# A change to a kernel

A Trainium2 kernel in raw Bass for eight cores. Each change is traced through the code before it is run; then its result is given, and at the end why.

## The inputs

From the reference program:

~~~python
D_MODEL = 1024
BATCH = 8
SEQ = 8192
DEPTH = 1
DEC_BATCH = 32
DEC_SEQ = 2048
PAST_LEN = 128
MIX_WIDTH = D_MODEL
W_A = MIX_WIDTH // 2
W_B = MIX_WIDTH - W_A
HEAD_DIM = 64
N_HEADS_A = W_A // HEAD_DIM
N_HEADS_B = W_B // HEAD_DIM
CONV_A = 3
CONV_B = 31
RMS_EPS = 1e-6
LN_EPS = 1e-5
IN_COLS = 4 * W_A + 3 * W_B
SPLITS = (W_A, 2 * W_A, 3 * W_A, 4 * W_A, 4 * W_A + W_B, 4 * W_A + 2 * W_B)
kernel_name = "hybrid_gated_conv_conformer_encoder"
def setup_inputs(seed: int = 0) -> dict:
    key = jax.random.key(seed)
    ks = jax.random.split(key, 16)
    f32 = jnp.float32
    D = D_MODEL
    x_prompt = jax.random.normal(ks[0], (BATCH, SEQ, D), f32)
    x_sample = jax.random.normal(ks[1], (DEC_BATCH, DEC_SEQ, D), f32)
    c_prompt = jax.random.normal(ks[2], (BATCH, D), f32)
    c_sample = jax.random.normal(ks[3], (DEC_BATCH, D), f32)
    norm_g = 1.0 + 0.02 * jax.random.normal(ks[4], (DEPTH, D), f32)
    w_ada = jax.random.normal(ks[5], (DEPTH, D, 3 * D), f32) * (D ** -0.5)
    b_ada = 0.02 * jax.random.normal(ks[6], (DEPTH, 3 * D), f32)
    w_in = jax.random.normal(ks[7], (DEPTH, D, IN_COLS), f32) * (D ** -0.5)
    conv_a_w = jax.random.normal(ks[8], (DEPTH, CONV_A, W_A), f32) * (CONV_A ** -0.5)
    conv_b_w = jax.random.normal(ks[9], (DEPTH, CONV_B, W_B), f32) * (CONV_B ** -0.5)
    conv_b_b = 0.02 * jax.random.normal(ks[10], (DEPTH, W_B), f32)
    ln_g = 1.0 + 0.02 * jax.random.normal(ks[11], (DEPTH, W_B), f32)
    ln_b = 0.02 * jax.random.normal(ks[12], (DEPTH, W_B), f32)
    w_out = jax.random.normal(ks[13], (DEPTH, MIX_WIDTH, D), f32) * (MIX_WIDTH ** -0.5)
    final_g = 1.0 + 0.02 * jax.random.normal(ks[14], (D,), f32)
    return {"x_prompt": x_prompt, "x_sample": x_sample, "c_prompt": c_prompt, "c_sample": c_sample,
            "norm_g": norm_g, "w_ada": w_ada, "b_ada": b_ada, "w_in": w_in,
            "conv_a_w": conv_a_w, "conv_b_w": conv_b_w, "conv_b_b": conv_b_b,
            "ln_g": ln_g, "ln_b": ln_b, "w_out": w_out, "final_g": final_g}
~~~

## The kernel

This version passes the check below. Parts that the changes do not touch are left out, as marked.

~~~python
import contextlib
import numpy as np
import concourse.bass as bass
import concourse.mybir as mybir
from concourse.bass_utils import run_bass_kernel_spmd
F32 = mybir.dt.float32
BF16 = mybir.dt.bfloat16
AF = mybir.ActivationFunctionType
ALU = mybir.AluOpType
D = 1024
NT = 512
INC = 3584
KB = 31
KA = 3
NQ = 8
UW = NT + 32
XW = NT + 4 * (NQ - 1)
RMS_EPS = 1e-6
LN_EPS = 1e-5
N_CORES = 8
SEQ_TILES = (16, 4, 4, 4, 4)
XBN = 6
N_CONST = 23
def build_nc(seq_tiles=SEQ_TILES):
    nseq = len(seq_tiles)
    n = sum(seq_tiles)
    tile_seq, tile_first, tile_last = [], [], []
    for s, cnt in enumerate(seq_tiles):
        for t in range(cnt):
            tile_seq.append(s)
            tile_first.append(t == 0)
            tile_last.append(t == cnt - 1)
    nc = bass.Bass("TRN2", target_bir_lowering=False)
    x_d = nc.dram_tensor("x", [n * NT, D], F32, kind="ExternalInput").ap()
    cT_d = nc.dram_tensor("cT", [D, nseq], F32, kind="ExternalInput").ap()
    ng_d = nc.dram_tensor("ngT", [128, 8], F32, kind="ExternalInput").ap()
    wada_d = nc.dram_tensor("w_ada", [D, 3 * D], F32, kind="ExternalInput").ap()
    bada_d = nc.dram_tensor("b_ada", [1, 3 * D], F32, kind="ExternalInput").ap()
    badaT_d = nc.dram_tensor("badaT", [128, 16], F32, kind="ExternalInput").ap()
    win_d = nc.dram_tensor("w_in", [D, INC], F32, kind="ExternalInput").ap()
    cbk_d = nc.dram_tensor("cbk", [128, 12], F32, kind="ExternalInput").ap()
    ca_d = nc.dram_tensor("caT", [128, 4 * KA], F32, kind="ExternalInput").ap()
    wsel_d = nc.dram_tensor("wsel", [128, 4 * 4 * NQ], F32, kind="ExternalInput").ap()
    cbb_d = nc.dram_tensor("cbbT", [128, 4], F32, kind="ExternalInput").ap()
    lng_d = nc.dram_tensor("lngT", [128, 4], F32, kind="ExternalInput").ap()
    lnb_d = nc.dram_tensor("lnbT", [128, 4], F32, kind="ExternalInput").ap()
    wout_d = nc.dram_tensor("w_out", [D, D], F32, kind="ExternalInput").ap()
    fg_d = nc.dram_tensor("fg", [1, D], F32, kind="ExternalInput").ap()
    y_d = nc.dram_tensor("y", [n * NT, D], F32, kind="ExternalOutput").ap()
    gate_d = nc.dram_tensor("gate_scratch", [nseq, D], F32).ap()
    with contextlib.ExitStack() as st:
        def sb(name, shape, dt):
            return st.enter_context(nc.sbuf_tensor(name, shape, dt))
        def ps(name, shape, dt):
            return st.enter_context(nc.psum_tensor(name, shape, dt))
        def sem(name):
            return st.enter_context(nc.semaphore(name))
        w_in_sb = sb("w_in_sb", [128, 8, INC], BF16)
        w_out_sb = sb("w_out_sb", [128, 8, D], BF16)
        WC = sb("WC", [128, 4, 4, NQ, 32], BF16)
        Bm = sb("Bm", [128, 128], BF16)
        Bn = sb("Bn", [128, 128], BF16)
        ident = sb("ident", [128, 128], BF16)
        gsT = sb("gsT", [128, 8, nseq], F32)
        shT = sb("shT", [128, 8, nseq], F32)
        fg_bc = sb("fg_bc", [128, D], F32)
        hraw = sb("hraw", [128, 8, NT], BF16)
        xs = [sb("xs%d" % i, [128, D], BF16) for i in range(2)]
        xt = sb("xt", [128, 32, 128], BF16)
        hT = sb("hT", [128, 8, NT], BF16)
        yT = [sb("yT%d" % i, [128, 8, NT], BF16) for i in range(3)]
        u_sb = [sb("u%d" % i, [128, 4, UW], BF16) for i in range(2)]
        X = sb("X", [128, 4, 4, XW], BF16)
        t1_sb = [sb("t1%d" % i, [128, 4, NT + 2], BF16) for i in range(2)]
        sqb = [sb("sq%d" % i, [128, NT], BF16) for i in range(3)]
        xb = [sb("xb%d" % i, [128, D], F32) for i in range(XBN)]
        TA = [sb("TA%d" % i, [128, NT], F32) for i in range(2)]
        TC = sb("TC", [128, NT], F32)
        TR = [sb("TR%d" % i, [128, NT], F32) for i in range(2)]
        vec = sb("vec", [128, 86], F32)
        pb = [ps("pb%d" % i, [128, NT], F32) for i in range(8)]
        CB, RB = pb[0:4], pb[4:8]
        CB0, RB0 = pb[4:8], pb[0:4]
        zq = [t[:] for t in sqb] + [xs[1][:, 0:NT]]
        bgate = sqb[0][:].bitcast(F32)
        scT = sqb[1][:].bitcast(F32).rearrange("p (k s) -> p k s", k=8)
        wsel = sqb[2][:].bitcast(F32)[:, 0:16 * NQ].rearrange("p (j g q) -> p j g q", j=4, g=4)
        t1f = t1_sb[1][:].rearrange("p j n -> p (j n)").bitcast(F32)
        identf, Cm = t1f[:, 0:128], t1f[:, 128:256]
        cT_sb = t1f[:, 256:256 + 8 * nseq].rearrange("p (k s) -> p k s", k=8)
        thc = t1f[:, 320:320 + 8 * nseq].rearrange("p (k s) -> p k s", k=8)
        dg, ngT, cbb = t1f[:, 400:432], t1f[:, 432:440], t1f[:, 456:460]
        badaT = t1f[:, 440:456].rearrange("p (t k) -> p t k", t=2)
        mod_sb, gsb = TC, sqb[2][:].bitcast(F32)
        ones = vec[:, 0:8]
        mhalf = vec[:, 8:12]
        caT = vec[:, 12:24]
        cbk = vec[:, 24:36]
        lng = vec[:, 36:40]
        lnb = vec[:, 40:44]
        cbs = vec[:, 44:48]
        dmy = vec[:, 48:50]
        ssA = vec[:, 50:54]
        msA = vec[:, 54:58]
        rsA = vec[:, 58:62]
        ssE = vec[:, 62:70]
        msE = vec[:, 70:78]
        rsE = vec[:, 78:86]
        wst = [yT[1][:].rearrange("p k n -> p (k n)").bitcast(F32),
               yT[2][:].rearrange("p k n -> p (k n)").bitcast(F32),
               w_out_sb[:, 0:4, :].rearrange("p k n -> p (k n)").bitcast(F32),
               w_out_sb[:, 4:8, :].rearrange("p k n -> p (k n)").bitcast(F32)]
        Xv = X[:].rearrange("p j g n -> p (j g n)").bitcast(F32)
        hv = hraw[:].rearrange("p k n -> p (k n)").bitcast(F32)
        yv = [t[:].rearrange("p k n -> p (k n)").bitcast(F32) for t in yT]
        gate_bc = hv[:, 0:D]
        def stage_of(kc, f):
            slot = (f + 1) % 3
            if kc < 4:
                return Xv[:, kc * D:(kc + 1) * D]
            if kc in (4, 7):
                return hv[:, D:2 * D]
            return yv[slot][:, D:2 * D] if kc == 5 else yv[slot][:, 0:D]
        hTv = hT[:].rearrange("p k n -> p (k n)").bitcast(F32)
        xtv = xt[:].rearrange("p k n -> p (k n)").bitcast(F32)
        x4 = xt[:].rearrange("p k n -> p (k n)").rearrange("p (q n) -> p q n", q=4)
        xblk = xt[:].rearrange("p (k a) n -> p k a n", a=4)
        sq_junk = [t[:].bitcast(BF16) for t in TR]
        s_const, s_cst2 = sem("const_made"), sem("const_late")
        s_th0, s_sct0, s_sct, s_sctz = sem("tanh_c"), sem("silu_c_half"), sem("silu_c"), sem("silu_c_zero")
        s_ld = {k: sem("ld_" + k) for k in ("cT", "ngT", "badaT", "wsel", "cbb", "caT", "cbk", "lng", "lnb", "fg")}
        s_wa = [sem("w_ada%d" % i) for i in range(4)]
        s_ldb = sem("b_gate")
        s_wi = [[sem("w_in%d_%d" % (b, k)) for k in range(4)] for b in range(7)]
        s_mod, s_modc, s_modt, s_gs0, s_gs, s_gt, s_gg, s_gst = (sem("mod_mm"), sem("mod_copy"), sem("mod_tr"), sem("gs_part"), sem("gs_made"),
                                                                sem("gate_mm"), sem("gate_add"), sem("gate_stored"))
        s_cbm, s_cbs, s_cbk, s_wcd, s_wcp = sem("cb_mm"), sem("cbs_made"), sem("cbk_half"), sem("wc_dve"), sem("wc_pool")
        s_xl = [sem("x_loaded%d" % b) for b in range(XBN)]
        s_yst = [sem("y_stored%d" % b) for b in range(XBN)]
        s_xll, s_ysl = [sem("xlast%d" % i) for i in range(4)], [sem("ylast%d" % i) for i in range(4)]
        s_sa, s_ms, s_ra, s_xs = sem("a_square"), sem("a_ms"), sem("a_rs"), sem("xs_made")
        s_xt, s_hr = sem("blocks_turned"), sem("hraw_moved")
        s_tp, s_hT = sem("pe_transposed"), sem("hT_made")
        s_mg, s_mv, s_ma, s_mc, s_mzb, s_mza, s_mb = (sem("mm_g"), sem("mm_v"), sem("mm_a"), sem("mm_c"), sem("mm_zb"), sem("mm_za"), sem("mm_b"))
        s_th, s_ai, s_gb, s_sz = sem("tanh_g"), sem("a_copied"), sem("gb_made"), sem("silu_za")
        s_u, s_uh, s_t1, s_t1h, s_ga = sem("u_made"), sem("u_halo"), sem("t1_made"), sem("t1_halo"), sem("ga_made")
        s_xf, s_cl0, s_cl = sem("X_filled"), sem("conv_tail_part"), sem("conv_tail")
        s_cap, s_ca = sem("conv_a_part"), sem("yA_made")
        s_cv, s_zc, s_ct, s_sq, s_vr, s_ln, s_rs, s_nm, s_so, s_yb = (sem("conv_done"), sem("z_copied"), sem("centred"), sem("squared"), sem("var_done"),
                                                                     sem("ln_var"), sem("rstd"), sem("normed"), sem("silu_z"), sem("yB_made"))
        s_dd, s_ad, s_sf, s_me, s_re, s_fs = sem("out_mm"), sem("res_added"), sem("y_squared"), sem("y_ms"), sem("y_rs"), sem("y_scaled")
        s_gl, s_fl, s_wo = sem("gate_bc"), [sem("wout_stage%d" % k) for k in range(8)], sem("w_out_made")
        order = []
        for i in range(n + 2):
            if i == 0:
                order += [("a", 0, q) for q in range(4)] + [("a", 1, q) for q in range(4) if n > 1]
            elif i < n - 1:
                order += [("a", i + 1, q) for q in range(4)]
            if 2 <= i and i - 2 < n - 1:
                order += [("d", i - 2, q) for q in range(4)]
        slot_of = {k: (m % XBN, m // XBN) for m, k in enumerate(order)}
        stores_before, freed = {}, {}
        for m, (kind, i, q) in enumerate(order):
            b = m % XBN
            if m >= XBN:
                pk, pi, pq = order[m - XBN]
                freed[(kind, i, q)] = (s_xs, 4 * pi + pq + 1) if pk == "a" else (s_yst[b], 16 * (stores_before[(pk, pi, pq)] + 1))
            stores_before[(kind, i, q)] = sum(1 for m2 in range(b, m, XBN) if order[m2][0] == "d")
        folds = {i: tile_seq[i - 1] for i in range(1, n + 1) if tile_first[i - 1]}
        fold_no = {i: k for k, i in enumerate(sorted(folds))}
        mm_blocks = {"g": 5, "v": 4, "a": 0, "c": 2, "zb": 6, "za": 3, "b": 1}
        whole_a = {i - 1 for i in folds} | {n - 2}
        def var_bank(c, j):
            if c == 0:
                return RB[j]
            return RB[((1, 2, 3, 1) if c == n - 1 else (1, 3, 1, 3))[j]]
        def out_bank(d, g):
            if d == n - 1:
                return RB[g % 4]
            return RB[((0, 0, 2, 3, 0, 1, 2, 3) if d == n - 2 else (0, 2, 0, 2, 0, 1, 2, 3))[g]]
        def tensor_program(pe):
            def strips(bank, kc, rhs_of, width, done):
                for g in range(4):
                    m = pe.matmul(bank[32 * g:32 * g + 32, 0:width], lhsT=scT[:, kc, :], rhs=rhs_of(g),
                                  start=(kc == 0), stop=(kc == 7), tile_position=(0, 32 * g))
                m.then_inc(done, 1)
            def transposes(kc, bank, half=0):
                pt = bank[:].bitcast(BF16)[:, half * NT:half * NT + NT]
                for sub in range(4):
                    m = pe.transpose(out=pt[:, sub * 128:(sub + 1) * 128], in_=x4[:, sub, kc * 128:(kc + 1) * 128], identity=ident[:])
                m.then_inc(s_tp, 1)
            def block0(name, banks, done):
                blk = mm_blocks[name]
                for kc in range(8):
                    pe.wait_ge(s_wi[blk][kc // 2], 16)
                    if name == "g":
                        pe.wait_ge(s_hT, kc + 1)
                    for j in range(4):
                        m = pe.matmul(banks[j][:], lhsT=w_in_sb[:, kc, blk * NT + j * 128:blk * NT + j * 128 + 128], rhs=hT[:, kc, :],
                                      start=(kc == 0), stop=(kc == 7))
                        if kc == 7:
                            m.then_inc(done, 1)
            def group(name, i, j, bank, done):
                col = mm_blocks[name] * NT + j * 128
                for kc in range(8):
                    if name == "g" and j == 0:
                        pe.wait_ge(s_hT, 8 * i + kc + 1)
                    m = pe.matmul(bank[:], lhsT=w_in_sb[:, kc, col:col + 128], rhs=hT[:, kc, :], start=(kc == 0), stop=(kc == 7))
                m.then_inc(done, 1)
            def out_group(d, g):
                bank = out_bank(d, g)
                sub, h = g // 2, g % 2
                for kc in range(8):
                    if g == 0 and kc < 4:
                        pe.wait_ge(s_ca, 4 * d + kc + 1)
                    elif g == 0:
                        pe.wait_ge(s_yb, 4 * d + kc - 3)
                    m = pe.matmul(bank[:], lhsT=yT[d % 3][:, kc, sub * 128:(sub + 1) * 128], rhs=w_out_sb[:, kc, h * NT:(h + 1) * NT],
                                  start=(kc == 0), stop=(kc == 7))
                m.then_inc(s_dd, 1)
            def conv(c, j, begun):
                nq = NQ - 1 if begun else NQ
                if begun:
                    pe.wait_ge(s_cl, 4 * c + j + 1)
                else:
                    pe.wait_ge(s_so, 4 * (c - 1) + j + 1)
                for q in range(nq):
                    for g in range(4):
                        m = pe.matmul(CB[j][32 * g:32 * g + 32, :], lhsT=WC[:, j, g, q, :], rhs=X[:, j, g, 4 * q:4 * q + NT],
                                      start=(q == 0 and not begun), stop=(q == nq - 1), tile_position=(0, 32 * g), skip_group_check=begun)
                m.then_inc(s_cv, 1)
            def centre(c, j):
                pe.wait_ge(s_zc, 4 * c + j + 1)
                pe.matmul(CB[j][:], lhsT=Bn[:], rhs=zq[j], start=False, stop=True, skip_group_check=True).then_inc(s_ct, 1)
            def var(c, j):
                bank = var_bank(c, j)
                pe.wait_ge(s_sq, 4 * c + j + 1)
                pe.matmul(bank[:], lhsT=Bm[:], rhs=zq[j], start=True, stop=True).then_inc(s_vr, 1)
# ... lines 239 to 390 left out
            def a_square(i, q):
                b, k = slot_of[("a", i, q)]
                act.wait_ge(s_xl[b], 16 * (k + 1))
                if i >= 1:
                    act.wait_ge(s_ms, i)
                if i >= 3:
                    act.wait_ge(s_yb, 4 * (i - 3) + 3 + q % 2)
                if q >= 2:
                    act.wait_ge(s_sa, 4 * i + q - 1)
                elif i >= 1:
                    act.wait_ge(s_sa, 4 * i)
                act.activation(out=sq_junk[q % 2], in_=xb[b][:], func=AF.Square, accum_out=ssA[:, q:q + 1]).then_inc(s_sa, 1)
            def ln_out(c, j):
                act.wait_ge(s_nm, 4 * c + (3, 4, 3, 4)[j])
                if c == 0 and j == 0:
                    act.wait_ge(s_ld["lng"], 16)
                    act.wait_ge(s_ld["lnb"], 16)
                if j >= 2:
                    act.wait_ge(s_yb, 4 * c + j - 1)
                act.activation(out=TR[j % 2][:], in_=CB[j][:], func=AF.Silu, scale=lng[:, j:j + 1], bias=lnb[:, j:j + 1]).then_inc(s_so, 1)
            def fin_square(d, q):
                act.wait_ge(s_ad, 8 * d + 2 * q + 2)
                if d == n - 1:
                    src = (hTv, xtv)[q // 2][:, (q % 2) * D:(q % 2 + 1) * D]
                else:
                    src = xb[slot_of[("d", d, q)][0]][:]
                act.wait_ge(s_xt, 4 * (min(d + 3, n - 1) - 1))
                if 4 * d + q >= 1:
                    act.wait_ge(s_sf, 4 * d + q)
                e = (4 * d + q) % 8
                act.activation(out=xs[0][:], in_=src, func=AF.Square, accum_out=ssE[:, e:e + 1]).then_inc(s_sf, 1)
# ... lines 422 to 434 left out
            def square(c, j):
                act.wait_ge(s_ct, 4 * c + j + 1)
                act.activation(out=zq[j], in_=CB[j][:], func=AF.Square, bias=cbs[:, j:j + 1], scale=1.0).then_inc(s_sq, 1)
            def rstd(c, j):
                act.wait_ge(s_vr, 4 * c + j + 1)
                if j >= 2:
                    act.wait_ge(s_nm, 4 * c + j - 1)
                elif c >= 1:
                    act.wait_ge(s_yb, 4 * (c - 1) + j + 3)
                if j < 2:
                    act.wait_ge(s_sa, 4 * min(c + 3, n))
                vbank = var_bank(c, j)
                act.activation(out=TR[j % 2][:], in_=vbank[:], func=AF.Ln, bias=LN_EPS, scale=1.0).then_inc(s_ln, 1)
                act.wait_ge(s_ln, 4 * c + j + 1)
                act.activation(out=TR[j % 2][:], in_=TR[j % 2][:], func=AF.Exp, scale=-0.5).then_inc(s_rs, 1)
            def pre_table(func, col):
                act.activation(out=dmy[:, col:col + 1], in_=ones[:, 0:1], func=func)
# ... lines 452 to 521 left out
            def ms_a(i):
                dve.wait_ge(s_sa, 4 * i + 4)
                if i >= 1:
                    dve.wait_ge(s_ra, i)
                dve.tensor_scalar(out=msA, in0=ssA, scalar1=1.0 / D, scalar2=RMS_EPS, op0=ALU.mult, op1=ALU.add).then_inc(s_ms, 1)
            def halo(i, bufs, w, made, done):
                cur_, prv = bufs[i % 2], bufs[1 - i % 2]
                dve.wait_ge(made, 4 * i + 4)
                if tile_first[i]:
                    m = dve.memset(cur_[:, :, 0:w], 0.0)
                else:
                    dve.tensor_copy(out=prv[:, :, NT + w:NT + 2 * w], in_=cur_[:, :, w:2 * w])
                    m = dve.tensor_copy(out=cur_[:, :, 0:w], in_=prv[:, :, NT:NT + w])
                if tile_last[i]:
                    m = dve.memset(cur_[:, :, NT + w:NT + 2 * w], 0.0)
                m.then_inc(done, 1)
# ... lines 538 to 569 left out
            def norm(c, j):
                dve.wait_ge(s_rs, 4 * c + j + 1)
                dve.scalar_tensor_tensor(out=CB[j][:], in0=CB[j][:], scalar=cbs[:, j:j + 1], in1=TR[j % 2][:],
                                         op0=ALU.add, op1=ALU.mult).then_inc(s_nm, 1)
            def rows(d, q):
                if d == n - 1:
                    return (hTv, xtv)[q // 2][:, (q % 2) * D:(q % 2 + 1) * D]
                return xb[slot_of[("d", d, q)][0]][:]
            def add(d, g):
                q, h = g // 2, g % 2
                bank = out_bank(d, g)
                dve.wait_ge(s_dd, 8 * d + g + 1)
                if h == 0 and d == n - 1:
                    dve.wait_ge(s_xll[q], 16)
                elif h == 0:
                    b, k = slot_of[("d", d, q)]
                    dve.wait_ge(s_xl[b], 16 * (k + 1))
                r = rows(d, q)[:, h * NT:(h + 1) * NT]
                dve.tensor_tensor(out=r, in0=bank[:], in1=r, op=ALU.add).then_inc(s_ad, 1)
            def fin_ms(d, q):
                e = (4 * d + q) % 8
                dve.wait_ge(s_sf, 4 * d + q + 1)
                dve.tensor_scalar(out=msE[:, e:e + 1], in0=ssE[:, e:e + 1], scalar1=1.0 / D, scalar2=RMS_EPS, op0=ALU.mult, op1=ALU.add).then_inc(s_me, 1)
            def fin_scale(d, q):
                e = (4 * d + q) % 8
                dve.wait_ge(s_re, 4 * d + q + 1)
                if d == 0 and q == 0:
                    dve.wait_ge(s_ld["fg"], 16)
                r = rows(d, q)
                dve.scalar_tensor_tensor(out=r, in0=r, scalar=rsE[:, e:e + 1], in1=fg_bc[:], op0=ALU.mult, op1=ALU.mult).then_inc(s_fs, 1)
            def modulate(i):
                s = tile_seq[i]
                dve.wait_ge(s_mb, 4 * i)
                dve.wait_ge(s_hr, 256 * (i - 1))
                for kc in range(8):
                    dve.tensor_scalar(out=hT[:, kc, :].rearrange("p (t r s) -> p t r s", t=4, r=4),
                                      in0=hraw[:, kc, :].rearrange("p (r t s) -> p t r s", r=4, t=4), scalar1=gsT[:, kc, s:s + 1], scalar2=shT[:, kc, s:s + 1],
                                      op0=ALU.mult, op1=ALU.add).then_inc(s_hT, 1)
            def turn_blocks(i, q):
                if q == 0 and i == 2:
                    dve.wait_ge(s_tp, 16)
                elif q == 0:
                    dve.wait_ge(s_hr, 256 * (i - 2))
                dve.wait_ge(s_xs, 4 * i + q + 1)
                dve.transpose(out=xt[:, :, 32 * q:32 * q + 32], in_=xs[q % 2][:]).then_inc(s_xt, 1)
            def modulate_bank(i, kc, bank, half=0):
                s = tile_seq[i]
                dve.wait_ge(s_tp, kc + 1 if i == 0 else 8 * i + 2 * (kc // 2) + 2)
                dve.tensor_scalar(out=hT[:, kc, :], in0=bank[:].bitcast(BF16)[:, half * NT:half * NT + NT], scalar1=gsT[:, kc, s:s + 1], scalar2=shT[:, kc, s:s + 1],
                                  op0=ALU.mult, op1=ALU.add).then_inc(s_hT, 1)
# ... lines 620 to 750 left out
                        norm(c, 2)
                        norm(c, 3)
                        add(d, 2)
                        conv_a(c, 3)
                        add(d, 3)
                        add(d, 4)
                        add(d, 5)
                        fin_ms(d, 0)
                        add(d, 6)
                        fin_ms(d, 1)
                        fin_scale(d, 0)
                        add(d, 7)
                        fin_scale(d, 1)
                        fin_ms(d, 2)
                elif c >= n:
                    for g in range(8):
                        add(d, g)
                        if g in (3, 5, 7):
                            fin_ms(d, (g - 3) // 2)
                        elif g in (4, 6):
                            fin_scale(d, (g - 4) // 2)
                    fin_scale(d, 2)
                    fin_ms(d, 3)
                    fin_scale(d, 3)
        def gpsimd_program(pool):
            made = [0]
            def const(op):
                made[0] += 1
                op.then_inc(s_const, 1)
            def again():
                pool.wait_ge(s_const, made[0])
            def mk_ident(t):
                const(pool.memset(t, 0.0))
                again()
                const(pool.affine_select(out=t, in_=t, compare_op=ALU.not_equal, fill=1.0, base=0, pattern=[[-1, 128]], channel_multiplier=1))
            def mk_block(t, val, diag=None):
                const(pool.memset(t, val))
                again()
                const(pool.affine_select(out=t[:, 0:64], in_=t[:, 0:64], compare_op=ALU.is_ge, fill=0.0, base=63,
                                         pattern=[[0, 64]], channel_multiplier=-1))
                const(pool.affine_select(out=t[:, 64:128], in_=t[:, 64:128], compare_op=ALU.is_ge, fill=0.0, base=-64,
                                         pattern=[[0, 64]], channel_multiplier=1))
                if diag is not None:
                    again()
                    const(pool.affine_select(out=t, in_=t, compare_op=ALU.not_equal, fill=diag, base=0, pattern=[[-1, 128]], channel_multiplier=1))
            def load_w_in(blk):
                for k2 in range(4):
                    pool.dma_start(out=w_in_sb[:, 2 * k2:2 * k2 + 2, blk * NT:(blk + 1) * NT],
                                   in_=win_d[k2 * 256:(k2 + 1) * 256, blk * NT:(blk + 1) * NT].rearrange("(k p) n -> p k n", p=128)).then_inc(s_wi[blk][k2], 16)
            def rs_a(i):
                pool.wait_ge(s_ms, i + 1)
                if i >= 1:
                    pool.wait_ge(s_xs, 4 * i)
                pool.tensor_tensor(out=rsA, in0=msA, in1=mhalf, op=ALU.pow).then_inc(s_ra, 1)
                pool.wait_ge(s_ra, i + 1)
                if i == 1:
                    pool.wait_ge(s_tp, 8)
                elif i >= 4:
                    pool.wait_ge(s_sf, 4 * (i - 3))
                for q in range(4):
                    b, k = slot_of[("a", i, q)]
                    if i >= 2 and 4 * (i - 2) + q >= 2:
                        pool.wait_ge(s_xt, 4 * (i - 2) + q - 1)
                    if i >= 3 and q == 1:
                        pool.wait_ge(s_vr, 4 * (i - 2))
                    if q == 2 and i - 2 in folds:
                        product(i - 2, 7)
                    pool.tensor_scalar(out=x4[:, q, :] if i < 2 else xs[q % 2][:], in0=xb[b][:], scalar1=rsA[:, q:q + 1], scalar2=1.0, op0=ALU.mult, op1=ALU.mult).then_inc(s_xs, 1)
            def y_b(c, j):
                pool.wait_ge(s_so, 4 * c + j + 1)
                pool.wait_ge(s_gb, 4 * c + j + 1)
                pool.tensor_tensor(out=yT[c % 3][:, 4 + j, :], in0=TR[j % 2][:], in1=yT[c % 3][:, 4 + j, :], op=ALU.mult).then_inc(s_yb, 1)
            def fin_rs(d, q):
                e = (4 * d + q) % 8
                pool.wait_ge(s_me, 4 * d + q + 1)
                pool.tensor_tensor(out=rsE[:, e:e + 1], in0=msE[:, e:e + 1], in1=mhalf[:, 0:1], op=ALU.pow).then_inc(s_re, 1)
            def product(i, kc):
                pool.wait_ge(s_fl[kc], 16 * (fold_no[i] + 1))
                pool.tensor_tensor(out=w_out_sb[:, kc, :], in0=stage_of(kc, i), in1=gate_bc, op=ALU.mult).then_inc(s_wo, 1)
            pool.memset(scT, 0.0).then_inc(s_sctz, 1)
            mk_ident(ident[:])
            mk_ident(identf)
            mk_block(Cm, -1.0 / 64, diag=63.0 / 64)
            mk_block(Bm[:], 1.0 / 64)
            mk_block(Bn[:], -1.0 / 64)
            const(pool.memset(dg, 0.0))
            for k4 in range(4):
                again()
                const(pool.affine_select(out=dg, in_=dg, compare_op=ALU.not_equal, fill=0.5, base=-32 * k4, pattern=[[-1, 32]], channel_multiplier=1))
            for t in u_sb:
                const(pool.memset(t[:], 0.0))
            const(pool.memset(ones, 1.0))
            const(pool.memset(mhalf, -0.5))
            again()
            pool.wait_ge(s_wa[1], 32)
            load_w_in(5)
            rs_a(0)
            for blk in (4, 0, 2, 6, 3, 1):
                load_w_in(blk)
            for i in range(n + 2):
                cur, c, d = i < n, i - 1, i - 2
                if i - 1 in folds:
                    pool.wait_ge(s_gl, 16 * (fold_no[i - 1] + 1))
                    if d - 1 >= 0:
                        pool.wait_ge(s_dd, 8 * d)
                    product(i - 1, 4)
                for j in range(4):
                    if 2 <= i <= n:
                        y_b(i - 2, j)
                    if j == 1 and d >= 1:
                        fin_rs(d - 1, 3)
                    if i - 1 in folds:
                        product(i - 1, j)
                if i - 1 in folds:
                    product(i - 1, 5)
                    product(i - 1, 6)
                if i == 0:
                    pool.wait_ge(s_ld["wsel"], 16)
                    for j in (1, 3):
                        pool.tensor_tensor(out=WC[:, j].rearrange("p g q c -> p (g q) c"),
                                           in0=wsel[:, j].rearrange("p g q -> p (g q)").unsqueeze(2).to_broadcast([128, 4 * NQ, 32]),
                                           in1=dg.unsqueeze(1).to_broadcast([128, 4 * NQ, 32]), op=ALU.mult).then_inc(s_wcp, 1)
                if i + 1 < n:
                    rs_a(i + 1)
                elif i - 1 in folds:
                    product(i - 1, 7)
                if i == n:
                    for j in range(4):
                        y_b(c, j)
                if d >= 0:
                    fin_rs(d, 0)
                    fin_rs(d, 1)
                    fin_rs(d, 2)
                if c >= n:
                    fin_rs(d, 3)
        def sync_program(sp):
            def small(t, dram, key):
                sp.dma_start(out=t, in_=dram).then_inc(s_ld[key], 16)
            def x_load(kind, i, q):
                b, k = slot_of[(kind, i, q)]
                if (kind, i, q) in freed:
                    sp.wait_ge(*freed[(kind, i, q)])
                r = i * NT + q * 128
                sp.dma_start(out=xb[b][:], in_=x_d[r:r + 128, :]).then_inc(s_xl[b], 16)
            def x_fill(c):
                sp.wait_ge(s_uh, min(c + 2, n))
                if c >= 1:
                    sp.wait_ge(s_cv, 4 * c)
                if c in folds:
                    sp.wait_ge(s_wo, 8 * fold_no[c] + 5)
                u = u_sb[c % 2]
                for g in range(4):
                    for k4 in range(4):
                        sp.dma_start(out=X[32 * k4:32 * k4 + 32, :, g, :], in_=u[32 * g:32 * g + 32, :, k4:k4 + XW]).then_inc(s_xf, 16)
            def move_blocks(i):
                if i - 2 in folds:
                    sp.wait_ge(s_wo, 8 * (fold_no[i - 2] + 1))
                if i >= 3:
                    sp.wait_ge(s_hT, 8 * i)
                sp.wait_ge(s_xt, 4 * (i - 1))
                for r in range(4):
                    for a in range(4):
                        sp.dma_start(out=hraw[32 * a:32 * a + 32, :, 128 * r:128 * r + 128], in_=xblk[32 * r:32 * r + 32, :, a, :]).then_inc(s_hr, 16)
            def y_store(d, q):
                sp.wait_ge(s_fs, 4 * d + q + 1)
                r = d * NT + q * 128
                if d == n - 1:
                    sp.dma_start(out=y_d[r:r + 128, :], in_=(hTv, xtv)[q // 2][:, (q % 2) * D:(q % 2 + 1) * D]).then_inc(s_ysl[q], 16)
                else:
                    b, k = slot_of[("d", d, q)]
                    sp.dma_start(out=y_d[r:r + 128, :], in_=xb[b][:]).then_inc(s_yst[b], 16)
            def w_ada_load(m):
                if m >= 4:
                    sp.wait_ge(s_mod, min(m - 3, 8))
                buf = wst[m % 4]
                if m < 8:
                    sp.dma_start(out=buf, in_=wada_d[m * 128:(m + 1) * 128, 0:2 * D]).then_inc(s_wa[m % 4], 16)
                else:
                    sp.dma_start(out=buf.rearrange("p (k n) -> p k n", k=2),
                                 in_=wada_d[(m - 8) * 256:(m - 7) * 256, 2 * D:3 * D].rearrange("(k p) n -> p k n", p=128)).then_inc(s_wa[m % 4], 16)
            def fold_load(i, kc):
                sp.dma_start(out=stage_of(kc, i), in_=wout_d[kc * 128:(kc + 1) * 128, :]).then_inc(s_fl[kc], 16)
            small(cT_sb, cT_d.rearrange("(k p) s -> p k s", p=128), "cT")
            for m in range(4):
                w_ada_load(m)
            for q in range(4):
                x_load("a", 0, q)
            small(ngT, ng_d, "ngT")
            small(badaT, badaT_d.rearrange("p (t k) -> p t k", t=2), "badaT")
            small(wsel, wsel_d.rearrange("p (j g q) -> p j g q", j=4, g=4), "wsel")
            small(cbb, cbb_d, "cbb")
            small(caT, ca_d, "caT")
            small(cbk, cbk_d, "cbk")
            small(lng, lng_d, "lng")
            small(lnb, lnb_d, "lnb")
            for m in range(4, 8):
                w_ada_load(m)
            for i in range(n + 2):
                cur, c, d = i < n, i - 1, i - 2
                if 1 <= i < n - 1:
                    for q in range(4):
                        x_load("a", i + 1, q)
                if i - 1 in folds:
                    if d - 1 >= 0:
                        sp.wait_ge(s_dd, 8 * d)
                    fold_load(i - 1, 5)
                    fold_load(i - 1, 6)
                    sp.wait_ge(s_wo, 8 * fold_no[i - 1] + 1)
                    fold_load(i - 1, 7)
                if d >= 1:
                    y_store(d - 1, 2)
                    y_store(d - 1, 3)
                if 1 <= i < n:
                    x_fill(i - 1)
                if i == 0:
                    sp.wait_ge(s_wi[2][3], 16)
                    for q in range(4):
                        x_load("a", 1, q)
                    small(fg_bc[:], fg_d.partition_broadcast(128), "fg")
                    sp.wait_ge(s_wi[3][3], 16)
                    for g in range(4):
                        sp.dma_start(out=bgate[32 * g:32 * g + nseq, :],
                                     in_=bada_d[0:1, 2 * D + 256 * g:2 * D + 256 * (g + 1)].partition_broadcast(nseq)).then_inc(s_ldb, 16)
                    for m in range(8, 12):
                        w_ada_load(m)
                if i == 1:
                    sp.wait_ge(s_gg, 4)
                    for g in range(4):
                        sp.dma_start(out=gate_d[:, 256 * g:256 * (g + 1)], in_=gsb[32 * g:32 * g + nseq, 0:256]).then_inc(s_gst, 16)
                if d >= 0 and d < n - 1:
                    for q in range(4):
                        x_load("d", d, q)
                if 1 <= i < n - 1:
                    move_blocks(i + 1)
                if i == n:
                    sp.wait_ge(s_mb, 4 * n)
                    sp.wait_ge(s_hr, 256 * (n - 2))
                    for q in range(4):
                        sp.dma_start(out=(hTv, xtv)[q // 2][:, (q % 2) * D:(q % 2 + 1) * D],
                                     in_=x_d[(n - 1) * NT + q * 128:(n - 1) * NT + (q + 1) * 128, :]).then_inc(s_xll[q], 16)
                if i in folds:
                    if i == 1:
                        sp.wait_ge(s_gst, 64)
                    if i + 1 < n:
                        sp.wait_ge(s_hT, 8 * (i + 2))
                    sp.dma_start(out=gate_bc, in_=gate_d[folds[i]:folds[i] + 1, :].partition_broadcast(128)).then_inc(s_gl, 16)
                    sp.wait_ge(s_cv, 4 * i)
                    for kc in range(5):
                        fold_load(i, kc)
                if i == n - 1:
                    x_fill(i)
                if d >= 0:
                    y_store(d, 0)
                    y_store(d, 1)
            y_store(n - 1, 2)
            y_store(n - 1, 3)
            for b in range(XBN):
                cnt = sum(1 for m, k in enumerate(order) if k[0] == "d" and m % XBN == b)
                if cnt:
                    sp.wait_ge(s_yst[b], 16 * cnt)
            for q in range(4):
                sp.wait_ge(s_ysl[q], 16)
        with nc.Block() as block:
            @block.tensor
            def _(e):
                tensor_program(e)
            @block.scalar
            def _(e):
                scalar_program(e)
            @block.vector
            def _(e):
                vector_program(e)
            @block.gpsimd
            def _(e):
                gpsimd_program(e)
            @block.sync
            def _(e):
                sync_program(e)
    return nc
def _core_inputs(k, x_prompt, x_sample, c_prompt, c_sample, shared):
    xs4 = x_sample[4 * k:4 * k + 4].reshape(-1, D)
    x = np.concatenate([x_prompt[k], xs4], axis=0)
    cT = np.ascontiguousarray(np.concatenate([c_prompt[k][None], c_sample[4 * k:4 * k + 4]], axis=0).T)
    m = {"x": np.ascontiguousarray(x, dtype=np.float32), "cT": cT.astype(np.float32)}
    m.update(shared)
    return m
def _wsel(w):
    out = np.zeros((4, 32, 4, 4, NQ), np.float32)
    wk = w.reshape(KB, 4, 4, 32)
    for q in range(NQ):
        for k4 in range(4):
            if 4 * q + k4 < KB:
                out[k4, :, :, :, q] = wk[4 * q + k4].transpose(2, 0, 1)
    return np.ascontiguousarray(out.reshape(128, 4 * 4 * NQ))
def _shared(norm_g, w_ada, b_ada, w_in, conv_a_w, conv_b_w, conv_b_b, ln_g, ln_b, w_out, final_g):
    f = lambda a: np.ascontiguousarray(np.asarray(a, dtype=np.float32))
    return {
        "ngT": f(np.asarray(norm_g)[0].reshape(8, 128).T),
        "w_ada": f(np.asarray(w_ada)[0]),
        "b_ada": f(np.asarray(b_ada)[0].reshape(1, 3 * D)),
        "badaT": f(np.asarray(b_ada)[0][:2 * D].reshape(16, 128).T),
        "w_in": f(np.asarray(w_in)[0]),
        "caT": f(np.asarray(conv_a_w)[0].reshape(KA, 4, 128).transpose(2, 1, 0).reshape(128, 4 * KA)),
        "wsel": _wsel(np.asarray(conv_b_w, dtype=np.float32)[0]),
        "cbk": f(np.asarray(conv_b_w)[0][28:31].reshape(3, 4, 128).transpose(2, 1, 0).reshape(128, 12)),
        "cbbT": f(np.asarray(conv_b_b)[0].reshape(4, 128).T),
        "lngT": f(np.asarray(ln_g)[0].reshape(4, 128).T),
        "lnbT": f(np.asarray(ln_b)[0].reshape(4, 128).T),
        "w_out": f(np.asarray(w_out)[0]),
        "fg": f(np.asarray(final_g).reshape(1, D)),
    }
def kernel(x_prompt, x_sample, c_prompt, c_sample, norm_g, w_ada, b_ada, w_in,
           conv_a_w, conv_b_w, conv_b_b, ln_g, ln_b, w_out, final_g):
    x_prompt = np.asarray(x_prompt, dtype=np.float32)
    x_sample = np.asarray(x_sample, dtype=np.float32)
    c_prompt = np.asarray(c_prompt, dtype=np.float32)
    c_sample = np.asarray(c_sample, dtype=np.float32)
    shared = _shared(norm_g, w_ada, b_ada, w_in, conv_a_w, conv_b_w, conv_b_b, ln_g, ln_b, w_out, final_g)
    nc = build_nc(SEQ_TILES)
    in_maps = [_core_inputs(k, x_prompt, x_sample, c_prompt, c_sample, shared) for k in range(N_CORES)]
    res = run_bass_kernel_spmd(nc, in_maps, core_ids=list(range(N_CORES)))
    y_prompt = np.empty_like(x_prompt)
    y_sample = np.empty_like(x_sample)
    for k in range(N_CORES):
        y = res.results[k]["y"]
        y_prompt[k] = y[:8192]
        y_sample[4 * k:4 * k + 4] = y[8192:].reshape(4, 2048, D)
    return (y_prompt, y_sample)
~~~

## The check

Each version is built for the chip and then run in the instruction-level simulator with its race detector on. The run must end, and the outputs must be finite and agree with the reference within bounds. A version can fail by a data race, a semaphore race, a deadlock, NaN or inf, wrong values, a read of memory that it has not written, or a refusal by the build. The simulator fills memory that was never written with NaN and refuses most reads of bytes that still belong to an earlier tile. The race detector takes semaphore waits and drains, with what follows from them, as order. Queue order serves between TensorE's matmuls and transposes, except in the row-tile case below; on another engine it does not order a compute instruction's write after an earlier compute instruction's read, whatever the distance. It also counts as data races, when nothing orders them, two engines on one PSUM bank and 32-partition quadrant, reads included; two matmuls from different row tiles of one tiling mode into one bank and quadrant; and two Pool instructions in which different Q7 cores both read or both write the same 16 partitions, the cores being counted from each operand's start partition. A wait on an engine's compute instruction covers its earlier compute instructions. Most reads of SBUF or PSUM bytes last written under another tensor's name are refused, padding included.

## Change 1, to the kernel above

~~~diff
--- before.py
+++ after.py
@@ -19,7 +19,7 @@
 LN_EPS = 1e-5
 N_CORES = 8
 SEQ_TILES = (16, 4, 4, 4, 4)
-XBN = 6
+XBN = 5
 N_CONST = 23
 def build_nc(seq_tiles=SEQ_TILES):
     nseq = len(seq_tiles)
@@ -948,8 +948,12 @@
             for i in range(n + 2):
                 cur, c, d = i < n, i - 1, i - 2
                 if 1 <= i < n - 1:
-                    for q in range(4):
+                    for q in range(3):
                         x_load("a", i + 1, q)
+                if d >= 1:
+                    y_store(d - 1, 2)
+                if 1 <= i < n - 1:
+                    x_load("a", i + 1, 3)
                 if i - 1 in folds:
                     if d - 1 >= 0:
                         sp.wait_ge(s_dd, 8 * d)
@@ -958,7 +962,6 @@
                     sp.wait_ge(s_wo, 8 * fold_no[i - 1] + 1)
                     fold_load(i - 1, 7)
                 if d >= 1:
-                    y_store(d - 1, 2)
                     y_store(d - 1, 3)
                 if 1 <= i < n:
                     x_fill(i - 1)
~~~

### Trace

1. The hunks in order.
- `XBN = 6` becomes 5: one `xb` buffer fewer. `s_xl`, `s_yst`, `slot_of`, `freed` and `stores_before` are all recomputed modulo 5.
- In `sync_program`, the "a" load of q=3 is split off and `y_store(d - 1, 2)` is put before it.
- The old `y_store(d - 1, 2)` after the fold loads goes; `y_store(d - 1, 3)` stays there.

2. Slots. `order` starts a0 (m=0-3), a1 (4-7), a2 (8-11), a3 (12-15), d0 (16-19), a4 (20-23), d1 (24-27), a5 (28-31). The load at m now waits for the user of m-5.
- a1 q1..q3 wait for `s_xs` 1, 2, 3. SP is already behind `s_wi[2][3]`, which Pool loads after `rs_a(0)`, so these close.
- a2 waits for `s_xs` 4 to 7. `rs_a(1)` has no wait inside its q loop, so 7 follows 6.
- a3 waits for `s_xs` 8 to 11. `move_blocks(2)` on SP in i=1 already waited `s_xt` 4, hence `s_xs` 12.

3. Middle trip, i=3.
- a4 q0 waits for `s_xs` 16, already implied by `move_blocks(3)`.
- a4 q1 and q2 wait for the stores of d0 q0 and q1, issued at the end of i=2.
- a4 q3 waits for the store of d0 q2, now issued just before it.
- d1 q0 waits for the store of d0 q3, issued earlier in the same trip.
- d1 q1, q2, q3 wait for `s_xs` 17, 18, 19.
- a5 q0 waits for `s_xs` 20, implied by `move_blocks(4)`.

Every store that a load waits for comes earlier on SP.

4. Does d1 q3 close a ring through DVE? `s_xs` 19 needs `s_xt` 9, which is `turn_blocks(4, 0)`, while `add(1, 6)` waits for d1 q3. `fin_square(1, 0)` waits `s_xt` 4*(4-1) = 12, and `fin_ms(d, 0)` stands before `add(d, 6)` in the printed tail. So all four turns of tile 4 precede `add(1, 6)`. The tail from `norm(c, 2)` holds no turn. `turn_blocks(4, 0)` itself waits for `s_hr` 512, from SP's trip i=2. No ring there.

5. Fold trips. In i=2, `s_xs` 15 stands after `product(1, 7)`, which needs `fold_load(1, 7)`; SP issues that before the d0 loads. In i=18, `fold_load(17, 5)` now stands behind `y_store(15, 2)` and a19 q3. The store needs `fin_rs(15, 2)`, which Pool runs at the end of i=17, ahead of `product(17, 4)`. Pool is therefore not held before giving that factor.

6. Does a4 q3 close a ring? It needs `fin_scale(0, 2)`. `ms_a(4)` waits `s_sa` 20, hence `a_square(4, 3)`, hence this load. If DVE had `ms_a(4)` first, both would stop. The order in the early part of the vector loop is left out, as is the ACT order in `scalar_program`. What is printed: `fin_ms(d, 2)` ends trip i=2, so its square and `fin_rs(0, 2)` need nothing of a4. `a_square(4, 0)` waits `s_yb` 7. Pool reaches that `y_b(1, 2)` only after `fin_rs(0, 3)`, which needs `fin_ms(0, 3)`. So in the working kernel `fin_ms(0, 3)` precedes `ms_a(4)`. The final branch places `fin_scale(d, 2)` before `fin_ms(d, 3)`; the same order in the steady trip would put the scale ahead of `ms_a(4)`. That is likely but not proved.

7. Last trips, n=32. d29 q0 follows a31 q3; d29 q1..q3 follow d28 q0..q2; d30 q0 follows d28 q3 and d30 q1..q3 follow d29 q0..q2. In i=32 the stores (29,2) and (29,3) precede the d30 loads. At i=31 and later the guard on a q3 is false and the stores still run once each. The final waits recount per slot from `order`.

8. Races and semaphores. A slot freed by an "a" user waits for Pool's `s_xs`, and Pool waited `s_ms`, which follows the ACT squares. A slot freed by a "d" user waits for the full store count. The Trainium skill's DMA page says only the full 16 means all data landed, and warns about two DMAs in flight sharing a semaphore. Between two loads or two stores of one slot there is always a completed use, so no two share `s_xl[b]` or `s_yst[b]` in flight. `rows`, `fin_square` and `y_store` all take the slot from `slot_of`.

9. SBUF use falls by 4 KiB a partition, and no operand is new. The riskiest access is the a(i+1) q3 load over d(i-3) q2. Its bytes are closed by `sp.wait_ge(*freed[(kind, i, q)])`; its progress rests on the DVE order in step 6. The remaining risk is a deadlock there; a pass is the forecast.

Verdict before the run: it passes the check (chance of passing: 78 in 100).

### Result

The version passed the check. It also gave the right result on a Trainium2 chip.

## Why change 1 passed

A near version deadlocked:

~~~text
DeadlockException: Deadlock detected!
simulate(): machine quiescent with 5 timeline(s) still parked — deadlock:
  Core 0: SP waits for an instruction of its own.
  Core 0: SP is stuck at I-26811 (EventSemaphore, just before kernel.py:894): y_stored3 (Sem170) is 0 and must be >= 16. SP I-26814 (DMACopy, kernel.py:921) would add 16, but comes 3 instructions after this wait, on the same engine; 23 more instructions would add to it.
[cut]
~~~

From that version to this one:

~~~diff
--- before.py
+++ after.py
@@ -949,6 +949,10 @@
                 cur, c, d = i < n, i - 1, i - 2
                 if 1 <= i < n - 1:
-                    for q in range(4):
+                    for q in range(3):
                         x_load("a", i + 1, q)
+                if d >= 1:
+                    y_store(d - 1, 2)
+                if 1 <= i < n - 1:
+                    x_load("a", i + 1, 3)
                 if i - 1 in folds:
                     if d - 1 >= 0:
@@ -959,5 +963,4 @@
                     fold_load(i - 1, 7)
                 if d >= 1:
-                    y_store(d - 1, 2)
                     y_store(d - 1, 3)
                 if 1 <= i < n:
~~~

With five buffers, `a4 q3` is load 23 and takes slot 3. Load 18, `d0 q2`, used that slot, so `freed` makes SP wait for `s_yst[3]` at 16, which `y_store(0, 2)` is the first to add. SP issues both, and a wait holds everything behind it on that engine. With six buffers, `a4 q3` waited for the store of `d0 q1`, issued at the end of trip 2.

The near version loads all four quarters before `y_store(d - 1, 2)`. Its message fits: SP is stuck on `y_stored3`, which is 0 and must be >= 16, and the adding DMACopy "comes 3 instructions after this wait, on the same engine". Trip 3 has no fold, so between the wait and that store stand only the `a4 q3` load and the store's own `s_fs` wait.

Here `y_store(d - 1, 2)` stands between the first three loads and `x_load("a", i + 1, 3)`. `a4 q1` and `a4 q2` need the stores of `d0 q0` and `d0 q1`, issued at the end of trip 2, and `d1 q0` needs `y_store(0, 3)`, earlier in its trip. The deciding rule comes from the code, and the message confirms it: on one issuing engine, an increment must not stand behind the wait that needs it.

The trace in hindsight. The forecast was right. Step 3 decided it: it put `a4 q3` behind the store of `d0 q2`, "now issued just before it", the wait and the store at which the near version stopped. The waits listed in steps 2, 3 and 7 hold, among them `s_xs` 17, 18, 19 for `d1 q1` to `q3`. Step 6 rested on left-out vector and scalar code and guessed that the steady trip scales `d0 q2` ahead of `ms_a(4)`. The pass settles that no such ring stops the run, while the exact order of the left-out lines stays unseen. The chip run gave the right result as well.

To carry over. When a buffer ring shrinks, recompute which earlier user each load waits for, and check that the store that frees the slot is issued before that wait when one engine issues both.
